# Transformer block: attention with rotary embedding, then top-4 mixture of experts

A Trainium2 kernel in Tile, and a series of changes to it. Each change is traced through the code, then its result is given.

The kernel runs attention on 512 tokens in `T` = 4 blocks of 128, then the output projection, a layer norm and a router, then 32 experts in the order that `PLAN` and the token counts set. Weights stream through `ring` and `ringb`, and `split_half` cuts them into `hi` and `lo` halves in the six slots per tag of `split`, which the PE multiplies. `scaled(t)` writes a normalised block to `hn` and to `h1d` in DRAM, from which indirect DMAs gather each expert's rows; `route(t)` picks four experts per token and `gates(t)` writes `G[:, t]`. Tile adds the semaphores from its access history, and `in_order()` also fixes each engine's order to the traced order inside its block. The pools of `pc` lie on the right side of SBUF, and `moe` and `mw` open after `pc` closes.

## The inputs

The reference program's inputs, by name, type and shape:

~~~text
x: float32 [1, 512, 1024]
positions: int32 [1, 512]
ln_in_g: float32 [1024]
ln_in_b: float32 [1024]
w_in: float32 [1, 1024, 1792]
b_in: float32 [1, 1792]
sinks: float32 [1, 8]
gn_g: float32 [1, 64]
gn_b: float32 [1, 64]
w_s: float32 [1, 8, 128, 128]
b_s: float32 [1, 8, 128]
w_out: float32 [1, 1024, 1024]
b_out: float32 [1, 1024]
ln1_g: float32 [1, 1024]
ln1_b: float32 [1, 1024]
w_router: float32 [1, 1024, 32]
b_router: float32 [1, 32]
w_gate_up: float32 [1, 32, 1024, 2048]
b_gate_up: float32 [1, 32, 2048]
w_down: float32 [1, 32, 1024, 1024]
b_down: float32 [1, 32, 1024]
ln2_g: float32 [1, 1024]
ln2_b: float32 [1, 1024]
~~~

## The kernel

This version passes the check below. Parts that the changes do not touch are left out, as marked.

~~~python
import math
from contextlib import ExitStack, contextmanager
import numpy as np
import concourse.bass as bass
import concourse.tile as tile
from concourse import mybir
from concourse._compat import with_exitstack
from concourse.masks import make_identity
F32 = mybir.dt.float32
F32R = mybir.dt.float32r
BF = mybir.dt.bfloat16
I32 = mybir.dt.int32
U32 = mybir.dt.uint32
U8 = mybir.dt.uint8
AF = mybir.ActivationFunctionType
OP = mybir.AluOpType
AX = mybir.AxisListType
PSUM = bass.MemoryType.PSUM
P = 128
D = 1024
S = 512
T = S // P
KT = D // P
HD = 64
NQ = 8
NKV = 2
E = 32
TOPK = 4
EPS = 1e-5
ALPHA = 2.0 ** 0.25
SEED = 1597463007.0 - 4194304.0
MAGIC = 12582912.0
NEG = -1e30
NRING_A = 3
NRING_B = 4
NSPLIT = 6
FM = 23
NPOOL = 6
PRE = 0
F1 = 3
F2 = 5
LOOK = 4
INV_FREQ = [float(v) for v in np.float32(500000.0) ** (-np.arange(0, 16, 2, dtype=np.float32) / np.float32(16))]
def _bits(v, n):
    m, e = math.frexp(v)
    return math.ldexp(round(math.ldexp(m, n)), e - n)
# ... lines 47 to 56 left out
PIF = 3.1415925
PLAN = "L SS SS X SS SS X SS SS " + "L " * 13 + "SS SS"
@with_exitstack
def kernel_body(ctx: ExitStack, tc: tile.TileContext, x, pos, gb_in, w_in, b_in, sinks,
# ... lines 61 to 63 left out
    def rows(ap, n):
        return bass.AP(tensor=ap.tensor, offset=ap.offset, ap=[[0, P], [1, n]])
    const = ctx.enter_context(tc.tile_pool(name="const", bufs=1))
    ring = ctx.enter_context(tc.tile_pool(name="ring", bufs=NRING_A, reuse_waits="tile"))
    split = ctx.enter_context(tc.tile_pool(name="split", bufs=NSPLIT))
    dram = ctx.enter_context(tc.tile_pool(name="dram", bufs=1, space=bass.MemoryType.DRAM))
    h1d = dram.tile([S, D], F32, name="h1d")
    keep = ctx.enter_context(tc.tile_pool(name="keep", bufs=1))
    late = ExitStack()
    psp = ExitStack()
    ps = [psp.enter_context(tc.tile_pool(name="psp", bufs=1, space=PSUM))]
    def ps_pair(tag):
        return ps[0].tile([P, 2, 512], F32, name=tag)
    def ps_one():
        return ps[0].tile([P, 512], F32, name="accA", bufs=T)
    def ps_acc():
        return ps[0].tile([P, 2, 512], F32, name="acc", bufs=3)
    def ps_m():
        return ps[0].tile([P, 512], F32, name="misc", bufs=2)
    rings = [(ring, NRING_A)]
    turn = [0]
    def ring_tile(shape):
        if len(rings) == 1:
            return ring.tile(shape, F32, name="raw")
        i = turn[0]
        turn[0] = (i + 1) % (NRING_A + NRING_B)
        return rings[0 if i < NRING_A else 1][0].tile(shape, F32, name="raw")
    def load_w(src):
        raw = ring_tile([P, 4, 512])
        nc.sync.dma_start(out=raw, in_=src)
        return raw
    last = {}
    @contextmanager
    def in_order():
        traced = nc.cur_bb.bb.instructions
        n = len(traced)
        yield
        for i in traced[n:]:
            if i.engine in last:
                tc.add_manual_dep(i, last[i.engine].name, mybir.DependencyInfo(
                    mybir.DependencyClass.NoSync, mybir.DependencyReason.DATA), reason="in_order")
            last[i.engine] = i
    lo_turn = [0, 1 << 30, 3]
    def split_half(src, eng=None):
        hi = split.tile([P, 2, 512], F32R, name="hi")
        lo = split.tile([P, 2, 512], F32R, name="lo")
        nc.scalar.copy(out=hi, in_=src)
        lo_turn[0] += 1
        late_ = lo_turn[0] - lo_turn[1]
        eng = eng or nc.gpsimd if eng or 0 <= lo_turn[0] - FM < NPOOL or (lo_turn[0] % 5 in (1, 3) if late_ < 0 else late_ == lo_turn[2]) else nc.vector
        eng.tensor_sub(lo, src, hi)
        return hi, lo
    class Stream:
        def __init__(self):
            self.raw, self.parts, self.taken, self.done = [], {}, 0, 0
        def add(self, raw):
            self.raw.append(raw)
        def ahead(self, eng=None):
            raw = self.raw[self.done // 2]
            self.parts[self.done] = split_half(raw[:, 2 * (self.done % 2):2 * (self.done % 2) + 2], eng)
            self.done += 1
        def take(self, look=LOOK, eng=None):
            q = self.taken
            self.taken += 1
            while self.done <= q + look and self.done < 2 * len(self.raw):
                self.ahead(eng)
            return self.parts.pop(q)
    stream = Stream()
    def neg_rsqrt(pool, dst, src, shape, scale, tag, vec=None):
        w = pool.tile([P, 3] + shape, F32, name=tag, bufs=2)
        a, y, z = w[:, 0], w[:, 1], w[:, 2]
        vec = vec or nc.vector
        vec.tensor_scalar(a, src, scale / 2, EPS / 2, op0=OP.mult, op1=OP.add)
        vec.tensor_scalar(y.bitcast(I32), a.bitcast(I32), -0.5, SEED, op0=OP.mult, op1=OP.add)
        for it in range(3):
            if shape == [1]:
# ... lines 140 to 147 left out
    def finish(pool, mv, n):
        rb = pool.tile([P, 2, n], F32, name="rb%d" % n, bufs=2)
        neg_rsqrt(pool, rb[:, 0], mv[:, :, 1], [n], 1.0, "nr%d" % n)
        nc.vector.tensor_mul(rb[:, 1], mv[:, :, 0], rb[:, 0])
        nc.vector.tensor_scalar(rb[:, 0], rb[:, 0], -1.0, None, op0=OP.mult)
        return rb[:, 0], rb[:, 1]
    ident = const.tile([P, P], F32)
    make_identity(nc, ident)
    hn = keep.tile([P, T, D], F32, name="hn")
    with ExitStack() as pc:
        def rpool(stack, name, bufs):
            return stack.enter_context(tc.tile_pool(name=name, bufs=bufs, side="right", reuse_waits="tile"))
        pw = rpool(pc, "pw", 1)
        wk = rpool(pc, "wk", 2)
        pi = pc.enter_context(ExitStack())
        pin = rpool(pi, "pin", 1)
# ... lines 164 to 167 left out
        gbt = pst.tile([16, P], F32, name="gbt")
        post = pst.tile([P, T], I32, name="post")
# ... lines 170 to 177 left out
        ones = pst.tile([P, P], F32, name="ones")
        nc.gpsimd.memset(ones, 1.0)
        mlow = pin.tile([P, P], F32, name="mlow")
        nc.gpsimd.affine_select(out=mlow, in_=ones, pattern=[[1, P]], compare_op=OP.is_ge, fill=0.0,
                                base=0, channel_multiplier=-1)
        mup = pin.tile([P, P], F32, name="mup")
        nc.gpsimd.affine_select(out=mup, in_=ones, pattern=[[-1, P]], compare_op=OP.is_gt, fill=0.0,
                                base=0, channel_multiplier=1)
        msel = pin.tile([P, P], U8, name="msel")
        tril = pin.tile([P, P], F32, name="tril")
# ... lines 188 to 190 left out
        inv = pst.tile([P, 8], F32, name="inv")
        for i in range(8):
            nc.gpsimd.memset(inv[:, i:i + 1], INV_FREQ[i])
        raw_kv = ring.tile([P, 4, 512], F32, name="raw")
# ... lines 195 to 197 left out
        bin_t = pin.tile([P, 768], F32, name="bin")
        nc.sync.dma_start(out=bin_t, in_=rows(b_in, 768))
        bg_raw = pst.tile([33, D], F32, name="bgr")
# ... lines 201 to 204 left out
        sink_t = pin.tile([P, NQ], F32, name="sink")
        bst = pin.tile([P, NQ], F32, name="bst")
        gng = pin.tile([P, HD], F32, name="gng")
        gnb = pin.tile([P, HD], F32, name="gnb")
        wst = pin.tile([P, NQ, P], F32, name="wst")
# ... lines 210 to 213 left out
        bo = pin.tile([P, D], F32, name="bo")
# ... lines 215 to 226 left out
        gb = pst.tile([P, 2, KT], F32, name="gb")
        nc.vector.tensor_copy(gb.rearrange("p a k -> p (a k)"), gbp[:, 0:16])
        tT = pw.tile([P, 2, KT, S], F32R, name="tT")
        def split_T(src_p, k):
            nc.scalar.copy(out=tT[:, 0, k], in_=src_p)
            nc.vector.tensor_sub(tT[:, 1, k], src_p, tT[:, 0, k])
        def three(o, t, k, hi, lo, first, last):
            a = tT[:, 0, k, t * P:(t + 1) * P]
            b = tT[:, 1, k, t * P:(t + 1) * P]
            nc.tensor.matmul(o, lhsT=a, rhs=hi, start=first, stop=False)
            nc.tensor.matmul(o, lhsT=a, rhs=lo, start=False, stop=False)
            nc.tensor.matmul(o, lhsT=b, rhs=hi, start=False, stop=last)
        st = {}
        def bn(t, j):
            if t not in st:
                st[t] = wk.tile([P, 2, 6], F32, name="st%d" % t, bufs=1)
            nc.vector.bn_stats(st[t][:, j], hn[:, t, j * 512:(j + 1) * 512])
        def norm_in(ts):
            mv = wk.tile([P, len(ts), 2], F32, name="mv%d" % len(ts))
            for j, t in enumerate(ts):
                nc.vector.bn_aggr(mv[:, j], st[t])
            r, b = finish(wk, mv, len(ts))
            for j, t in enumerate(ts):
                nc.vector.tensor_scalar(hn[:, t], hn[:, t], r[:, j:j + 1], b[:, j:j + 1], op0=OP.mult, op1=OP.add)
        def turn_in(ts, q, eng):
# ... lines 252 to 255 left out
            hf = pst.tile([P, kn, n * P], F32, name="hf%d" % n, bufs=2)
# ... lines 257 to 273 left out
        def query(t, q):
            hi, lo = wq[q]
            for j in range(2):
                k = 2 * q + j
                three(accq[t], t, k, hi[:, j], lo[:, j], k == 0, k == KT - 1)
        def keyval(t, q):
            hi, lo = (w.rearrange("p a b -> p (a b)").rearrange("p (k n) -> p k n", n=256) for w in wkv[q])
            for j in range(4):
                k = 4 * q + j
                three(akv[:, t], t, k, hi[:, j], lo[:, j], k == 0, k == KT - 1)
        NA = T * 8
        trm = pin.tile([P, 3, NA], F32, name="trm")
        def rotary():
            posf = pst.tile([P, T], F32, name="posf")
            nc.gpsimd.tensor_copy(posf, post)
            ang = pst.tile([P, T, 8], F32, name="ang")
# ... lines 290 to 292 left out
            mq = pst.tile([P, 4, NA], F32, name="mq")
            v = nc.gpsimd
            pr = pst.tile([P, 3, NA], F32, name="pr")
            def mul_add(a, n, c):
                p = pr if len(a.shape) == 3 else pr[:, 0]
                v.tensor_scalar(p, n, c, None, op0=OP.mult)
                v.tensor_add(a, a, p)
            def rnd(dst, src, scale):
                v.tensor_scalar(dst, src, scale, MAGIC, op0=OP.mult, op1=OP.add)
                v.tensor_scalar(dst, dst, -MAGIC, None, op0=OP.add)
# ... lines 303 to 310 left out
            nred = pst.tile([P, 3, NA], F32, name="nred")
            def reduce(a, n):
                rnd(n, a, 1.0 / PI2)
                for cc in (C1, C2, C3):
                    mul_add(a, n, -cc)
# ... lines 316 to 328 left out
        with in_order():
# ... lines 330 to 369 left out
            sc = pin.tile([P, 2, T, 8], F32, name="sc")
# ... lines 371 to 375 left out
            bg = pin.tile([33, D], F32R, name="bg")
            nc.scalar.copy(out=bg, in_=bg_raw)
            nc.vector.tensor_sub(bg[32:33], bg_raw[32:33], bg[32:33])
            oner = pin.tile([33, P], F32R, name="oner")
# ... lines 380 to 383 left out
        qk = pin.tile([P, T, 640], F32, name="qk")
        vt = pin.tile([P, T, 128], F32, name="vt")
        gu = pin.tile([P, T, 512], F32, name="gu")
        gv = pin.tile([P, T, 512], F32, name="gv")
        gvh = gv.rearrange("p t (h d) -> p t h d", d=HD)
        kT = att.tile([P, NKV, 2, S], F32R, name="kT")
        def rope(t0, c0, nh):
# ... lines 391 to 393 left out
            r = pin.tile([P, 4] + sh[1:], F32, name="rp%d" % nh)
# ... lines 395 to 401 left out
        def bias_q(t):
            nc.vector.tensor_add(qk[:, t, 0:512], accq[t], bin_t[:, 0:512])
        def bias_kv(t):
            nc.vector.tensor_add(qk[:, t, 512:640], akv[:, t, 0:128], bin_t[:, 512:640])
            nc.vector.tensor_add(vt[:, t], akv[:, t, 128:256], bin_t[:, 640:768])
# ... lines 407 to 449 left out
        def out_half(t, k, parts=None):
            hi, lo = (parts or first[1])[k % 4 // 2]
            three(first[0][t], t, k, hi[:, k % 2], lo[:, k % 2], k == 0, k == KT - 1)
        fill = gating()
        def run(n):
            for _ in range(n):
                next(fill, None)
        H, hT_ = {}, {}
        def heads(n):
            kh = att.tile([P, NKV, 2, 2, HD], F32R, name="kh")
# ... lines 460 to 463 left out
            qh = att.tile([P, NQ, 2, HD], F32R, name="qh")
# ... lines 465 to 468 left out
        def turn_k(n):
            khf = H[n][0].bitcast(F32)
            pt = ps_m()
            for g in range(NKV):
                for a in range(2):
                    i = g * 2 + a
                    nc.tensor.transpose(pt[:, i * P:(i + 1) * P], khf[:, g, a].rearrange("p a d -> p (a d)"), ident)
            nc.scalar.copy(out=kT[:, :, :, n * P:(n + 1) * P], in_=pt.rearrange("p (g a q) -> p g a q", g=2, a=2))
        def turn_q(n, g):
            qhf = H[n][1].bitcast(F32)
            pt = ps_m()
            for j in range(4):
                nc.tensor.transpose(pt[:, j * P:(j + 1) * P], qhf[:, g * 4 + j].rearrange("p a d -> p (a d)"), ident)
            qT = att.tile([P, 4, P], F32R, name="qT", bufs=2)
            nc.scalar.copy(out=qT, in_=pt.rearrange("p (h q) -> p h q", h=4))
            hT_[n, g] = qT
        A = {}
        empty = [att.tile([P, 4, P], F32, name="sb", bufs=2) for _ in range(2)]
        for sb in empty:
            nc.gpsimd.memset(sb, NEG)
        def scores(n, g):
# ... lines 490 to 495 left out
            if n:
                sb = att.tile([P, 4, P], F32, name="sb", bufs=2)
# ... lines 498 to 501 left out
        def largest(n, g):
            sp, sb = A[n, g]
            nc.vector.copy_predicated(sb, msel[:, None, :].to_broadcast([P, 4, P]), sp[:, :, P:256])
            sm = att.tile([P, 5, 4], F32, name="sm", bufs=2)
# ... lines 506 to 511 left out
        def exps(n, g):
            sb, sm = A[n, g]
            nc.scalar.activation(sm[:, 2], sm[:, 2], AF.Exp)
            for j in range(4):
                nc.scalar.activation(sb[:, j], sb[:, j], AF.Exp, bias=sm[:, 1, j:j + 1], scale=1.0,
                                     accum_out=sm[:, 3, j:j + 1])
        def turn_p(n, g):
# ... lines 519 to 523 left out
            pcur = att.tile([P, 4, P], F32, name="pcur", bufs=2)
            nc.vector.tensor_mul(pcur, ptv, mlow[:, None, :].to_broadcast([P, 4, P]))
            pprv = None
            if n:
                pprv = att.tile([P, 4, P], F32, name="pprv", bufs=2)
# ... lines 529 to 542 left out
        def weighted(n, g):
            po, sm = A.pop((n, g))
            nc.vector.tensor_tensor(qk[:, n, g * 256:(g + 1) * 256].rearrange("p (h d) -> p h d", d=HD),
                                    po[:, 0:256].rearrange("p (h d) -> p h d", d=HD),
                                    sm[:, 4, :, None].to_broadcast([P, 4, HD]), op=OP.mult)
        def gate_norm():
            gm = pin.tile([P, 2, T, NQ], F32, name="gm")
# ... lines 550 to 571 left out
        def residual_in():
            nc.vector.tensor_scalar(gbb, gbb, ALPHA, None, op0=OP.mult)
            nc.gpsimd.tensor_add(gbb[:, 1], gbb[:, 1], bo)
            yield
            for t in range(T):
                nc.gpsimd.tensor_mul(hn[:, t], hn[:, t], gbb[:, 0])
                nc.gpsimd.tensor_add(hn[:, t], hn[:, t], gbb[:, 1])
                yield
# ... lines 580 to 659 left out
        rt = ctx.enter_context(tc.tile_pool(name="rt", bufs=1, reuse_waits="tile"))
        ring_b = late.enter_context(tc.tile_pool(name="ringb", bufs=NRING_B, reuse_waits="tile"))
        rings.append((ring_b, NRING_B))
        wk2 = rpool(pc, "wk2", 2)
        l1 = [wk2.tile([P, D], F32, name="bc") for _ in range(2)]
# ... lines 665 to 667 left out
        wr = wk2.tile([P, KT, E], F32, name="wr", bufs=1)
        nc.sync.dma_start(out=wr, in_=w_router.rearrange("o (k p) e -> p (o k) e", p=P))
        lb = wk2.tile([KT, P], F32, name="lb", bufs=1)
        nc.sync.dma_start(out=lb, in_=ln1_b.rearrange("o (k p) -> (o k) p", p=P))
        brt = wk2.tile([P, E], F32, name="brt", bufs=1)
        nc.sync.dma_start(out=brt, in_=rows(b_router, E))
        wrh = wk2.tile([P, KT, 2, E], F32R, name="wrh", bufs=1)
# ... lines 675 to 677 left out
        def iota(tile_ap, n, base=0, cm=0):
            nc.gpsimd.iota(tile_ap, pattern=[[1, n]], base=base, channel_multiplier=cm,
                           allow_small_or_imprecise_dtypes=True)
        prow = rt.tile([P, 1], F32, name="prow")
        iota(prow, 1, cm=1)
        ie = rt.tile([P, E], F32, name="ie")
        iota(ie, E)
        slot1 = rt.tile([P, 2 * P], F32, name="slot1")
        nc.gpsimd.memset(slot1[:, 192:256], -1.0)
        iota(slot1[:, 0:192], 192, base=1)
        itok = rt.tile([P, S], F32, name="itok")
        iota(itok, S)
        oneb = rt.tile([P, P], BF, name="oneb")
        nc.gpsimd.memset(oneb, 1.0)
        before = rt.tile([P, P], BF, name="before")
        nc.gpsimd.affine_select(out=before, in_=oneb, pattern=[[1, P]], compare_op=OP.is_gt, fill=0.0,
                                base=0, channel_multiplier=-1)
        mhalf = rt.tile([P, 2, P], F32, name="mhalf")
        nc.gpsimd.memset(mhalf, 1.0)
        nc.gpsimd.memset(mhalf[:, 1, 64:P], 0.0)
        base = rt.tile([P, E], F32, name="base")
        nc.vector.tensor_scalar(base, ie, -1.0, float(E - 1), op0=OP.mult, op1=OP.add)
        nc.vector.memset(base[:, 0:1], 1.0e6)
        tmpc = rt.tile([P, 4], F32, name="tmpc")
# ... lines 702 to 708 left out
        zro = rt.tile([P, E], F32, name="zro")
        nc.gpsimd.memset(zro, 0.0)
        aux = rt.tile([P, T, E, 4], F32R, name="aux")
        aux0 = rt.tile([P, T, 4], F32R, name="aux0")
        tok = rt.tile([P, T, 2], F32R, name="tok")
# ... lines 714 to 717 left out
            nc.vector.tensor_scalar(tok[:, t], zro[:, 0:2], prow, float(t * P), op0=OP.add, op1=OP.add)
            nc.vector.tensor_scalar(aux0[:, t, 0:1], zro[:, 0:1], prow, float(t * P), op0=OP.add, op1=OP.add)
        two = wk2.tile([2 * E, E], F32, name="two", bufs=1)
        for j in range(2):
            nc.gpsimd.tensor_copy(two[j * E:(j + 1) * E], ident[j * E:(j + 1) * E, j * E:(j + 1) * E])
        bt = rt.tile([P, D], F32R, name="bt")
        braw = wk2.tile([P, D], F32, name="braw", bufs=1)
        for j in range(4):
            nc.sync.dma_start(out=braw[j * E:(j + 1) * E], in_=b_gu[0, :, j // 2 * D:j // 2 * D + D])
        sp2 = [stream.take(5 - q) for q in range(6)]
        G = keep.tile([P, T, E], F32, name="G")
        M2 = rt.tile([P, T, 4, E], BF, name="M2")
        M2f = rt.tile([P, T, E], F32, name="M2f")
        def hidden():
            return wk2.tile([P, KT, 2, P], F32R, name="hT", bufs=1)
        def router_bias():
            pt = ps_m()
            nc.tensor.transpose(pt[:, 0:KT], lb, ident[0:KT, 0:KT])
            lbT = wk2.tile([P, KT], F32, name="lbT", bufs=1)
            nc.vector.tensor_copy(lbT, pt[:, 0:KT])
            yield
            pt = ps_m()
            for k in range(KT):
                nc.tensor.matmul(pt[0:1, 0:E], lhsT=lbT[:, k:k + 1], rhs=wr[:, k], start=k == 0, stop=k == KT - 1)
            row = wk2.tile([1, E], F32, name="row", bufs=1)
            nc.vector.tensor_copy(row, pt[0:1, 0:E])
            yield
            pt = ps_m()
            nc.tensor.matmul(pt[:, 0:E], lhsT=mhalf[0:1, 0], rhs=row, start=True, stop=True)
            nc.vector.tensor_add(brt, brt, pt[:, 0:E])
            yield
        Q, L = {}, {}
        def second(t, ks):
            if t not in L:
                L[t] = ps_one() if t else ps_pair("accD")[:, 0]
            for k in ks:
                hi, lo = sp2[2 + k // 2]
                three(L[t], t, k, hi[:, k % 2], lo[:, k % 2], k == 0, k == KT - 1)
        def add(t, c):
            if t not in Q:
                Q[t] = wk2.tile([P, 4], F32, name="q1")
            h = hn[:, t, c * 512:(c + 1) * 512]
            a = L[t] if c else first[0][t]
            nc.vector.scalar_tensor_tensor(h, a, 1.0, h, op0=OP.mult, op1=OP.add, accum_out=Q[t][:, c:c + 1])
        def center(t):
            q = Q[t]
            nc.vector.tensor_scalar(q[:, 2:3], q[:, 0:1], q[:, 1:2], -1.0 / D, op0=OP.add, op1=OP.mult)
            junk = wk2.tile([P, D], BF, name="junk", bufs=1)
            nc.scalar.activation(junk, hn[:, t], AF.Square, bias=q[:, 2:3], scale=1.0, accum_out=q[:, 3:4])
            gm = L[t, "g"] = wk2.tile([P, D], F32, name="gm", bufs=1)
            for c in range(2):
                cs = slice(c * 512, c * 512 + 512)
                nc.vector.scalar_tensor_tensor(gm[:, cs], hn[:, t, cs], q[:, 2:3], l1[0][:, cs], op0=OP.add, op1=OP.mult)
            neg_rsqrt(wk, q[:, 3:4], q[:, 3:4], [1], 1.0 / D, "nr1", nc.gpsimd if t < T - 1 else nc.vector)
        def turn_h(t):
            hT = L[t, "h"] = hidden()
            for c in range(2):
                pt = ps_m()
                for j in range(4):
                    k = c * 4 + j
                    nc.tensor.transpose(pt[:, j * P:(j + 1) * P], L[t, "g"][:, k * P:(k + 1) * P], ident)
                pv = pt.rearrange("p (k q) -> p k q", k=4)
                ks = slice(c * 4, c * 4 + 4)
                nc.scalar.copy(out=hT[:, ks, 0], in_=pv)
                nc.vector.tensor_sub(hT[:, ks, 1], pv, hT[:, ks, 0])
        def logits(t):
            hT, pl = L[t, "h"], L[t]
            for k in range(KT):
                nc.tensor.matmul(pl[0:2 * E, 0:2 * P], lhsT=wrh[:, k].rearrange("p a e -> p (a e)"), rhs=hT[:, k],
                                 start=k == 0, stop=k == KT - 1)
            lt = wk.tile([2 * E, 2 * P], F32, name="lt")
            nc.scalar.copy(out=lt, in_=pl[0:2 * E, 0:2 * P])
            L[t, "t"] = lt
        def gather_logits(t):
            lt = L[t, "t"]
            pl = L[t, "l"] = ps_m()
            for j in range(2):
                nc.tensor.matmul(pl[:, 0:E], lhsT=lt[:, j * P:(j + 1) * P], rhs=two, start=j == 0, stop=j == 1)
        def scaled(t):
            r, g = Q[t][:, 3:4], L[t, "g"]
            if t < T - 1:
                nc.scalar.activation(hn[:, t], g, AF.Copy, scale=r)
                nc.gpsimd.tensor_add(hn[:, t], hn[:, t], l1[1])
            else:
                for c in range(2):
                    cs = slice(c * 512, (c + 1) * 512)
                    nc.vector.scalar_tensor_tensor(hn[:, t, cs], g[:, cs], r, l1[1][:, cs], op0=OP.mult, op1=OP.add)
            (nc.gpsimd if t < T - 1 else nc.scalar).dma_start(out=h1d[t * P:(t + 1) * P, :], in_=hn[:, t])
        def route(t):
            lg = wk.tile([P, E], F32, name="lg")
            nc.vector.scalar_tensor_tensor(lg, L[t, "l"][:, 0:E], Q[t][:, 3:4], brt, op0=OP.mult, op1=OP.add)
            m8 = wk.tile([P, 8], F32, name="m8")
            i8 = wk.tile([P, 8], U32, name="i8")
            tk = rt.tile([P, 4, 4], F32, name="tk%d" % (t % 2))
            nc.vector.max(out=m8, in_=lg)
            nc.vector.tensor_scalar(tk[:, 2, 0:1], m8[:, 0:1], -1.0, None, op0=OP.mult)
            nc.scalar.activation(tk[:, 1], m8[:, 0:4], AF.Exp, bias=tk[:, 2, 0:1], scale=1.0,
                                 accum_out=tk[:, 2, 1:2])
            nc.vector.max_index(i8, m8, lg)
            nc.vector.tensor_copy(tk[:, 0], i8[:, 0:4])
            eq = rt.tile([P, 4, E], F32, name="eq%d" % (t % 2))
            sh = [P, 4, E]
            nc.vector.tensor_tensor(eq, ie[:, None, :].to_broadcast(sh), tk[:, 0, :, None].to_broadcast(sh), op=OP.is_equal)
            nc.vector.reduce_sum(M2f[:, t], eq.rearrange("p j e -> p e j"), axis=AX.X)
            nc.vector.tensor_copy(M2[:, t, 0], M2f[:, t])
            L[t, "k"] = tk, eq
        def gates(t):
            tk, eq = L[t, "k"]
            sh = [P, 4, E]
            nc.vector.tensor_tensor(eq, eq, tk[:, 1, :, None].to_broadcast(sh), op=OP.mult)
            nc.vector.reduce_sum(G[:, t], eq.rearrange("p j e -> p e j"), axis=AX.X)
            nc.vector.reciprocal(tk[:, 2, 2:3], tk[:, 2, 1:2])
            nc.vector.tensor_scalar(G[:, t], G[:, t], tk[:, 2, 2:3], None, op0=OP.mult)
        pp = []
        def places(t):
            if not pp:
                pp.append(ps_pair("accD")[:, 0])
            o = pp[0][:, t * E:(t + 1) * E]
            for u in range(t):
                nc.tensor.matmul(o, lhsT=oneb, rhs=M2[:, u, 0], start=u == 0, stop=False)
        def place_own(t):
            nc.tensor.matmul(pp[0][:, t * E:(t + 1) * E], lhsT=before, rhs=M2[:, t, 0], start=t == 0, stop=True)
        rb = router_bias()
        with in_order():
            for t in range(T + 1):
                if t < T:
                    for k in range(4, KT):
                        out_half(t, k, sp2)
                    add(t, 0)
                if t == T:
                    for u in range(T):
                        places(u)
                        if u < T - 1:
                            place_own(u)
                if t:
                    turn_h(t - 1)
                if t < T:
                    second(t, range(0, 3))
                if t:
                    logits(t - 1)
                if t == T:
                    scaled(t - 1)
                if t == 0:
                    next(rb)
                if t < T:
                    second(t, range(3, 5))
                if t == 0:
                    next(rb)
                if t:
                    gather_logits(t - 1)
                    route(t - 1)
                if 1 < t <= T:
                    gates(t - 2)
                if t < T:
                    second(t, range(5, 7))
                if t == 0:
                    next(rb)
                if t < T:
                    second(t, range(7, 8))
                    add(t, 1)
                    center(t)
                if 0 < t < T:
                    scaled(t - 1)
                if t == 1:
                    nc.scalar.copy(out=bt, in_=braw)
                    for j in (1, 3):
                        nc.gpsimd.tensor_sub(bt[j * E:(j + 1) * E], braw[j * E:(j + 1) * E], bt[j * E:(j + 1) * E])
    moe = late.enter_context(tc.tile_pool(name="moe", bufs=1, reuse_waits="tile"))
    mw = late.enter_context(tc.tile_pool(name="mw", bufs=2, reuse_waits="tile"))
    words = plan.split()
    nx, nl, ns = words.count("X"), words.count("L"), 2 * words.count("SS")
    assert words[0] == "L" and nx + nl + ns == E
    nxt = {"X": 1, "L": 1 + nx, "SS": nx + nl}
    steps = []
    for i, w in enumerate(words):
        if i == 0:
            steps.append((0, "L", 0))
        elif w == "SS":
            steps += [(nxt[w], "S", 0), (nxt[w] + 1, "S", 1)]
            nxt[w] += 2
        else:
            steps.append((nxt[w], w, 0))
            nxt[w] += 1
    cap = [0] * E
    for r, w, _ in steps:
        cap[r] = {"X": 192, "L": 128, "S": 64}[w]
    XT, XG, SL, YH = {}, {}, {}, {}
    u0 = (0, 0, False)
    tab = moe.tile([P, 3, T, E], F32R, name="tab")
    tabf = tab.bitcast(F32)
    oh0 = rt.tile([P, T, P], F32R, name="oh0")
    with in_order():
        place_own(T - 1)
        pv = pp[0][:, 0:T * E].rearrange("p (t e) -> p t e", e=E)
        v0 = rt.tile([P, T], F32, name="v0")
        nc.vector.scalar_tensor_tensor(v0, pv[:, :, 0], 1.0, M2f[:, :, 0], op0=OP.add, op1=OP.mult)
        for t in range(T):
            nc.vector.tensor_scalar(oh0[:, t], slot1[:, 0:P], v0[:, t:t + 1], None, op0=OP.is_equal)
        pi0 = ps_m()
        for t in range(T):
            nc.tensor.matmul(pi0[:, 0:2], lhsT=oh0[:, t], rhs=tok[:, t], start=t == 0, stop=t == T - 1)
        idx0 = rt.tile([P, 1], I32, name="idx0")
        nc.vector.tensor_copy(idx0, pi0[:, 0:1])
        xg0 = rt.tile([P, D], F32, name="xg0")
        nc.gpsimd.indirect_dma_start(out=xg0, out_offset=None, in_=h1d,
                                     in_offset=bass.IndirectOffsetOnAxis(ap=idx0[:, :1], axis=0))
        XG[u0] = xg0
        gates(T - 1)
        nc.vector.scalar_tensor_tensor(tab[:, 0], pv, 1.0, M2f, op0=OP.add, op1=OP.mult)
    nc.vector.tensor_copy(tab[:, 1], G)
    nc.vector.tensor_sub(tab[:, 2], G, tab[:, 1])
    nc.vector.tensor_copy(aux0[:, :, 1:3], tabf[:, 1:3, :, 0].rearrange("p a t -> p t a"))
    psp.close()
    ps[0] = ctx.enter_context(tc.tile_pool(name="ps", bufs=1, space=PSUM, reuse_waits="tile"))
    vpos = moe.tile([P, T, E], F32, name="vpos")
    perm = moe.tile([P, E], F32, name="perm")
    permr = moe.tile([E, E], F32R, name="permr")
    order = keep.tile([1, E], I32, name="order")
    over = keep.tile([1, E + 1], I32, name="over")
    god = dram.tile([P, T, E], F32, name="god")
    def routing():
        nc.vector.tensor_copy(M2[:, :, 1:4], M2[:, :, 0:1].to_broadcast([P, T, 3, E]))
        pc_ = ps_m()
        for t in range(T):
            nc.tensor.matmul(pc_[:, 0:1], lhsT=M2[:, t].rearrange("p a e -> p (a e)"), rhs=oneb[:, 0:1],
                             start=t == 0, stop=t == T - 1)
        pr_ = ps_m()
        for t in range(T):
            nc.tensor.matmul(pr_[:, 0:E], lhsT=oneb, rhs=M2[:, t, 0], start=t == 0, stop=t == T - 1)
        cc = moe.tile([P, 2], F32, name="cc")
        nc.vector.tensor_copy(cc[:, 0:1], pc_[:, 0:1])
        nc.vector.scalar_tensor_tensor(cc[:, 1:2], cc[:, 0:1], float(E), tmpc[:, 2:3], op0=OP.mult, op1=OP.add)
        rowk = moe.tile([P, E], F32, name="rowk")
        nc.vector.scalar_tensor_tensor(rowk, pr_[:, 0:E], float(E), base, op0=OP.mult, op1=OP.add)
        nc.vector.tensor_scalar(rowk, rowk, cc[:, 1:2], None, op0=OP.is_gt)
        nc.vector.reduce_sum(cc[:, 0:1], rowk, axis=AX.X)
        nc.vector.tensor_scalar(perm, ie, cc[:, 0:1], None, op0=OP.is_equal)
        nc.vector.tensor_copy(permr, perm[0:E])
        po_ = ps_m()
        nc.tensor.matmul(po_[0:1, 0:E], lhsT=prow[0:E], rhs=perm[0:E], start=True, stop=True)
        nc.vector.tensor_copy(order, po_[0:1, 0:E])
    def tables():
        trt = mw.tile([E, 3, S], F32R, name="y")
        for j in range(3):
            pg = ps_m()
            for t in range(T):
                nc.tensor.transpose(pg[0:E, t * P:(t + 1) * P], tabf[:, j, t], ident)
            nc.vector.tensor_copy(trt[:, j], pg[0:E])
            yield
        pg = ps_m()
        for j in range(3):
            for t in range(T):
                nc.tensor.matmul(pg[:, (j * T + t) * E:(j * T + t + 1) * E], lhsT=trt[:, j, t * P:(t + 1) * P],
                                 rhs=permr, start=True, stop=True)
        pv = pg[:, 0:3 * T * E].rearrange("p (j t e) -> p j t e", j=3, t=T)
        nc.vector.tensor_copy(vpos, pv[:, 0])
        for j in range(2):
            nc.vector.tensor_copy(aux[:, :, :, 1 + j], pv[:, 1 + j])
        yield
        capr = mw.tile([P, E], F32, name="capr", bufs=1)
        nc.gpsimd.memset(capr, 64.0)
        nc.gpsimd.memset(capr[:, 0:1 + nx + nl - 1], 128.0)
        if nx:
            nc.gpsimd.memset(capr[:, 1:1 + nx], 192.0)
        gover = mw.tile([P, T, E], F32, name="sh", bufs=1)
        nc.vector.tensor_tensor(gover, vpos, capr[:, None, :].to_broadcast([P, T, E]), op=OP.is_gt)
        ovs = mw.tile([P, E], F32, name="capr2", bufs=1)
        nc.vector.reduce_sum(ovs, gover.rearrange("p t e -> p e t"), axis=AX.X)
        pg = ps_m()
        nc.tensor.matmul(pg[0:1, 0:E], lhsT=slot1[:, 0:1], rhs=ovs, start=True, stop=True)
        nc.vector.tensor_copy(over[:, 0:E], pg[0:1, 0:E])
        ovt = mw.tile([1, 1], F32, name="ovt", bufs=1)
        nc.vector.reduce_sum(ovt, pg[0:1, 0:E], axis=AX.X)
        nc.vector.tensor_copy(over[:, E:E + 1], ovt)
        gsum = mw.tile([P, T, E], F32, name="oh", bufs=1)
        nc.gpsimd.tensor_add(gsum, aux.bitcast(F32)[:, :, :, 1], aux.bitcast(F32)[:, :, :, 2])
        nc.gpsimd.tensor_mul(gover, gover, gsum)
        nc.gpsimd.dma_start(out=god, in_=gover)
        yield
    def residual():
        wdn = mw.tile([3 * E, S], F32R, name="sh", bufs=1)
        braw = mw.tile([3 * E, D], F32, name="sg")
        for j in range(3):
            nc.gpsimd.dma_start(out=braw[j * E:(j + 1) * E], in_=b_dn[0])
        bdn = mw.tile([3 * E, D], F32R, name="y")
        nc.scalar.copy(out=bdn, in_=braw)
        nc.vector.tensor_sub(bdn[E:E2], braw[E:E2], bdn[E:E2])
        gl = mw.tile([P, T, 3, E], F32, name="oh", bufs=1)
        for j, a in enumerate((1, 1, 2)):
            nc.gpsimd.tensor_copy(gl[:, :, j], tabf[:, a])
        pg = ps_m()
        for t in range(T):
            nc.tensor.transpose(pg[0:3 * E, t * P:(t + 1) * P], gl[:, t].rearrange("p a e -> p (a e)"), ident)
        nc.vector.tensor_copy(wdn, pg[0:3 * E])
        for t in range(T):
            for c in range(2):
                pg = ps_m()
# ... lines 1015 to 1022 left out
    def expert(i):
        r = steps[i][0]
        if i == 0:
            return 0
        if r not in regs:
            regs[r] = nc.sync.value_load(order[0:1, r:r + 1], min_val=0, max_val=E - 1)
        return regs[r]
# ... lines 1030 to 1041 left out
    def fetch_cols(i, c):
        raw = ring_tile([P, 4, 512])
        for j in range(2):
            src = dnv[0, bass.ds(expert(i), 1), 2 + j].rearrange("o p (q d) -> p (o q) d", q=2)
            nc.sync.dma_start(out=raw[:, 2 * j:2 * j + 2], in_=src[:, :, c * 512:(c + 1) * 512])
        stream.add(raw)
    def prep(u):
        r, off, pair = u
        oh = mw.tile([P, T, P], F32R, name="oh", bufs=1)
        wq = 64 if pair and not off else P
        for q in range(P // wq):
            for t in range(T):
                nc.vector.tensor_scalar(oh[:, t, q * wq:(q + 1) * wq], slot1[:, off:off + wq],
                                        vpos[:, t, r + q:r + q + 1], None, op0=OP.is_equal)
        yield
        pa = ps_m()
        na = 4 * (P // wq)
        for t in range(T):
            nc.tensor.matmul(pa[:, 0:na], lhsT=oh[:, t],
                             rhs=aux[:, t, r:r + na // 4].rearrange("p r a -> p (r a)"),
                             start=t == 0, stop=t == T - 1)
        sl = mw.tile([P, 4], F32, name="sl", bufs=5)
        idx = mw.tile([P, 1], I32, name="idx", bufs=2)
# ... lines 1065 to 1067 left out
        nc.vector.tensor_add(sl[:, 1:2], sl[:, 1:2], sl[:, 2:3])
        nc.vector.tensor_copy(idx, sl[:, 0:1])
        SL[u] = sl
        xg = mw.tile([P, D], F32, name="xg", bufs=1)
        nc.gpsimd.indirect_dma_start(out=xg, out_offset=None, in_=h1d,
                                     in_offset=bass.IndirectOffsetOnAxis(ap=idx[:, :1], axis=0))
        XG[u] = xg
        yield
    def prep_t(u):
        pair = u[2]
        xg = XG.pop(u)
        xT = mw.tile([P, KT, 2, P], F32R, name="xT")
        XT[u] = xT
        for c in range(2):
            pt = ps_m()
            for j in range(4):
                k = c * 4 + j
                nc.tensor.transpose(pt[:, j * P:(j + 1) * P], pick(xg, k), ident)
            split_pair(xT, c, pt, pair)
            yield
    def pick(ap, k):
        a = (k // 2) * 2 * P + k % 2
        return ap[:, a:a + 2 * P - 1:2]
# ... lines 1091 to 1101 left out
    def scatter(u):
        sh = mw.tile([P, S], F32R, name="sh", bufs=1)
# ... lines 1104 to 1126 left out
    def drain(g):
        for _ in g:
            pass
    def drain_all():
        while side:
            drain(side.pop(0)[0])
    def chain(gs):
        for g in gs:
            yield from g
    def units(i):
        r, w, m = steps[i]
        if w == "X":
            return [(r, 0, False), (r, P, True)]
        if w == "L":
            return [(r, 0, False)]
        return [(r - m, 0, True)]
    def mms(outs, src, pair, hs, ls, first, last):
        for o, h, l in zip(outs, hs, ls):
            st = src[0]
            nc.tensor.matmul(o, lhsT=st, rhs=h, start=first, stop=False)
            nc.tensor.matmul(o, lhsT=st, rhs=l, start=False, stop=last and pair)
        if not pair:
            for o, h in zip(outs, hs):
                nc.tensor.matmul(o, lhsT=src[1], rhs=h, start=False, stop=last)
    routing()
    pa0 = ps_m()
    for t in range(T):
        nc.tensor.matmul(pa0[:, 0:4], lhsT=oh0[:, t], rhs=aux0[:, t], start=t == 0, stop=t == T - 1)
    SL[u0] = mw.tile([P, 4], F32, name="sl", bufs=5)
    nc.vector.tensor_copy(SL[u0][:, 0:3], pa0[:, 0:3])
# ... lines 1157 to 1159 left out
    NS = len(steps)
# ... lines 1161 to 1169 left out
    def fetch_next():
        if todo:
            i, j = todo.pop(0)
            if i < NS - 1 or j < 10:
                fetch(i, j)
            else:
                fetch_cols(i, j - 10)
# ... lines 1177 to 1179 left out
    def begin(i):
        r, w, m = steps[i]
        us = units(i)
        sels = {}
        for pair in sorted({u[2] for u in us}):
            sels[pair] = mw.tile([P, P], F32R, name="sel%d" % pair, bufs=1)
            nc.vector.tensor_scalar(sels[pair], mhalf[:, int(pair)], perm[:, r:r + 1], None, op0=OP.mult)
        state[i] = dict(us=us, sels=sels, pend=[], hT={}, dn=None)
# ... lines 1188 to 1190 left out
    def load_group(u):
        n = groups.index(u)
        if u not in XG:
            yield from prep(u)
            yield 6
        yield from prep_t(u)
        if n + 1 < len(groups):
            yield from prep(groups[n + 1])
# ... lines 1199 to 1212 left out
    def swiglu(i, accs, c):
        r, w, m = steps[i]
        st = state[i]
        for u, acc in zip(st["us"], accs):
            pair = u[2]
            n_ = 64 if pair else P
            g = mw.tile([P, 2, 512], F32, name="sg")
# ... lines 1220 to 1229 left out
            def tr(u=u, g=g, pair=pair, n_=n_):
# ... lines 1231 to 1234 left out
                d = [mw.tile([P, 4, P], F32R, name="hT%d" % c, bufs=3) for _ in range(1 if pair else 2)]
# ... lines 1236 to 1284 left out
    def settle(left=0):
        while len(scat) > left:
            ent = scat.pop(0)
            if ent in side:
                side.remove(ent)
                drain(ent[0])
    def output(i, u, a, y, c, end=False):
        m = steps[i][2]
        h = slice(0, P)
        if u[2]:
            h, o = slice(m * 64, m * 64 + 64), slice(64 - m * 64, 128 - m * 64)
            if end:
                ys = mw.tile([P, 1, 512], F32, name="sg")
            else:
                ys = mw.tile([P, 1, 512], F32, name="ys", bufs=1)
# ... lines 1300 to 1305 left out
    def y_tile(i, u):
        if steps[i][1:] != ("S", 1):
            settle(1)
            YH[u] = mw.tile([P, 2, 2, 512], F32R, name="y")
        return YH[u]
# ... lines 1311 to 1320 left out
    def norm_params():
        gb2 = ring.tile([P, 4, 512], F32, name="raw").rearrange("p a b -> p (a b)").rearrange("p (a d) -> p a d", d=D)
        nc.sync.dma_start(out=gb2[:, 0], in_=rows(ln2_g, D))
        nc.sync.dma_start(out=gb2[:, 1], in_=rows(ln2_b, D))
        nc.gpsimd.tensor_scalar(gb2[:, 0], gb2[:, 0], -1.0, None, op0=OP.mult)
        return gb2
    def norm_out(sums, gb2):
        q = rt.tile([P, 2, T], F32, name="q2")
        zs = [ring.tile([P, 4, 512], F32, name="raw") for _ in range(2)]
# ... lines 1330 to 1335 left out
        for ts in ((0, 1), (2, 3)):
# ... lines 1337 to 1339 left out
            r = q[:, 1, ts[0]:ts[0] + 2]
            neg_rsqrt(rt, r, r, [2], 1.0 / D, "nrz")
            if not ts[0]:
                nc.vector.tensor_mul(q[:, 0, 0:1], q[:, 0, 0:1], q[:, 1, 0:1])
# ... lines 1344 to 1351 left out
    def ending():
# ... lines 1353 to 1359 left out
        sh = mw.tile([P, S], F32R, name="sh", bufs=1)
# ... lines 1361 to 1363 left out
        sums = rt.tile([P, T, 2], F32, name="sum2")
        def place(t, c):
            pt = ps_m()
            for j in range(2):
                nc.tensor.matmul(pt, lhsT=sh[0:n, t * P:(t + 1) * P], rhs=y[0:n, j, c], start=j == 0, stop=j == 1)
            h = hn[:, t, c * 512:(c + 1) * 512]
            nc.vector.scalar_tensor_tensor(h, pt, 1.0, h, op0=OP.mult, op1=OP.add, accum_out=sums[:, t, c:c + 1])
# ... lines 1371 to 1406 left out
    with tc.If(some > 0), ExitStack() as po:
        ob = po.enter_context(tc.tile_pool(name="ob", bufs=1))
        ow = po.enter_context(tc.tile_pool(name="ow", bufs=2))
        xa = ob.tile([P, 2, KT, S], F32R, name="xa")
        ha = ob.tile([P, 2, KT, S], F32R, name="ha")
        for t in range(T):
            xt = ow.tile([P, D], F32, name="xt")
# ... lines 1414 to 1421 left out
        with tc.For_i(0, E, 1) as rv:
            more = nc.values_load(over[0:1, bass.ds(rv, 1)], min_val=0, max_val=S)
            with tc.If(more > 0):
                ev = nc.sync.value_load(order[0:1, bass.ds(rv, 1)], min_val=0, max_val=E - 1)
                gcol = ow.tile([P, T], F32, name="gcol")
                nc.sync.dma_start(out=gcol, in_=god[:, :, bass.ds(rv, 1)].rearrange("p t o -> p (t o)"))
                def dense(src, c, k, raw_src, accs):
                    raw = ow.tile([P, 512], F32, name="raw2")
                    nc.sync.dma_start(out=raw.rearrange("p (g j) -> p g j", j=raw_src.shape[-1]), in_=raw_src)
                    hi = ow.tile([P, 512], F32R, name="hi2")
                    lo = ow.tile([P, 512], F32R, name="lo2")
# ... lines 1433 to 1440 left out
                for c in range(4):
                    br = ow.tile([P, 2, 256], F32, name="br")
# ... lines 1443 to 1447 left out
                    for t in range(T):
                        g = ow.tile([P, 2, 256], F32, name="g2")
# ... lines 1450 to 1469 left out
        sums = ob.tile([P, T, 2], F32, name="sums")
        nc.vector.reduce_sum(sums, hn.rearrange("p t (c d) -> p t c d", c=2), axis=AX.X)
        norm_out(sums, norm_params())
_OUT = (1, 512, 1024)
# ... lines 1474 to 1485 left out
def kernel(**inputs):
# ... lines 1487 to 1490 left out
    for name, a in _layout(inputs).items():
        arrays[f"in_{name}_dram"] = a
        args.append(nc.dram_tensor(f"in_{name}_dram", a.shape, mybir.dt.from_np(a.dtype), kind="ExternalInput").ap())
    args.append(nc.dram_tensor("out_0_dram", _OUT, F32, kind="ExternalOutput").ap())
# ... lines 1495 to 1499 left out
~~~

## The check

Each version is built for the chip and then run in the instruction-level simulator with its race detector on. The run must end, and the outputs must be finite and agree with the reference within bounds. A version can fail by a data race (a PSUM bank conflict among them), a semaphore race, a deadlock, NaN or inf, wrong values, a read of memory that it has not written, or a refusal by the build. The simulator fills memory that was never written with NaN and refuses most reads of bytes that still belong to an earlier tile. Tile gives a tile its slot at its first write; tiles of one tag take their slots in the order in which the code first writes them, while other ready work may be reordered; a deadlock over slots is found when the kernel is built.

## Change 1, to the kernel above

~~~diff
--- before.py
+++ after.py
@@ -866,8 +866,8 @@
                 if t:
                     gather_logits(t - 1)
                     route(t - 1)
-                if 1 < t <= T:
-                    gates(t - 2)
+                if t == T:
+                    scaled(t - 1)
                 if t < T:
                     second(t, range(5, 7))
                 if t == 0:
~~~

The change replaces the loop's `gates(t - 2)` call with a call of `scaled(t - 1)` at `t == T`, keeping the earlier `scaled` calls. Two things are to be checked: whether running `scaled(T - 1)` twice leaves `hn[:, T - 1]` and its `h1d` rows with the same values, and whether every `G[:, t]` is written before `tab` is built from `G`.

For `t` = 3 `scaled` takes its `else` branch: `hn[:, t, cs]` becomes `g[:, cs]` times `r` plus `l1[1][:, cs]`. It reads `gm`, `Q[3][:, 3:4]` and `l1[1]`, never the old `hn`. Between the two calls stand `gather_logits(3)` and `route(3)`, which write none of these. No later `center` replaces `gm`, so the second call computes the same values and stores them to `h1d` rows 384 to 511 again. Tile orders the rewrite of `hn` behind the first store, so this place holds.

`G` is `[P, T, E]` in `keep`, and a call `gates(t)` fills one slice of it, `G[:, t]`, through `reduce_sum` and a scaling in place. The loop's `gates(t - 2)` ran at `t` = 2, 3 and 4 and filled slices 0, 1 and 2. It is gone, and `gates(T - 1)` in the next block fills slice 3 alone.

Then `nc.vector.tensor_copy(tab[:, 1], G)` reads all 4 × 32 = 128 columns per partition. 96 of them were never written, and the simulator refuses this read of `G`; on a chip, leftover bytes would become gate weights.

Verdict: it reads memory that it has not written, or goes out of bounds.

Result: the version read memory that it had not written, or went out of bounds.

~~~text
RuntimeError: Attempt to read data for sbuf tensor G_1618 (id: 191) accessed memory that's partially uninitialized
~~~

## Change 2, to the kernel above

~~~diff
--- before.py
+++ after.py
@@ -808,7 +808,7 @@
             nc.vector.scalar_tensor_tensor(lg, L[t, "l"][:, 0:E], Q[t][:, 3:4], brt, op0=OP.mult, op1=OP.add)
             m8 = wk.tile([P, 8], F32, name="m8")
             i8 = wk.tile([P, 8], U32, name="i8")
-            tk = rt.tile([P, 4, 4], F32, name="tk%d" % (t % 2))
+            tk = wk.tile([P, 4, 4], F32, name="tk")
             nc.vector.max(out=m8, in_=lg)
             nc.vector.tensor_scalar(tk[:, 2, 0:1], m8[:, 0:1], -1.0, None, op0=OP.mult)
             nc.scalar.activation(tk[:, 1], m8[:, 0:4], AF.Exp, bias=tk[:, 2, 0:1], scale=1.0,
~~~

The change allocates `tk` in `wk` under one rotating tag instead of two alternating names in `rt`, and leaves `eq` in `rt`. Two things are to be checked: whether each `tk` stays in its slot until its `gates` call although `route` runs one block ahead, and whether `gates(T - 1)` can read the last `tk` after `pc` closes and `moe` and `mw` open.

`wk` is opened by `rpool(pc, "wk", 2)`, so the tag `tk` has two slots. `route(b)` runs in iteration `t` = b + 1 and `gates(b)` in iteration b + 2, just after `route(b + 1)`. At that point two tiles live, those of blocks b and b + 1. `route(b + 2)` first writes `tk` in iteration b + 3, by a Vector `tensor_scalar`, and the reads of `gates(b)` are Vector instructions that `in_order()` puts before it. Two slots carry four blocks without a wait on later work.

`gates(T - 1)` comes in the second block, after `pc` closes, and the release of the last `tk` depends on it. Ahead of it on Vector are `v0`, four writes of `oh0` and `idx0`, all in `rt`, fed by `pp`, `M2f`, `slot1` and `pi0`. `xg0` is in `rt` as well. The block's one tile from `moe` is `tab`, whose first write is traced behind `gates(T - 1)`. Should `tab` or a later `mw` tile need the bytes of `tk`, it waits for a call in front of it, and that call waits for none of them.

Verdict: it passes the check.

Result: the version passed the check.

## Change 3, to the kernel above

~~~diff
--- before.py
+++ after.py
@@ -815,7 +815,7 @@
                                  accum_out=tk[:, 2, 1:2])
             nc.vector.max_index(i8, m8, lg)
             nc.vector.tensor_copy(tk[:, 0], i8[:, 0:4])
-            eq = rt.tile([P, 4, E], F32, name="eq%d" % (t % 2))
+            eq = wk.tile([P, 4, E], F32, name="eq")
             sh = [P, 4, E]
             nc.vector.tensor_tensor(eq, ie[:, None, :].to_broadcast(sh), tk[:, 0, :, None].to_broadcast(sh), op=OP.is_equal)
             nc.vector.reduce_sum(M2f[:, t], eq.rearrange("p j e -> p e j"), axis=AX.X)
~~~

The change allocates `eq` in `wk` under one rotating tag instead of two alternating names in `rt`, and leaves `tk` in `rt`. Two things are to be checked: whether `gates(T - 1)` can read and overwrite the last `eq` after `pc` closes without `moe` or `mw` tiles needing its bytes earlier in Vector order, and whether `wk` holds enough `eq` slots for `route` running ahead of `gates`.

In the second `in_order()` block Vector runs `v0`, four writes of `oh0`, `idx0`, then `gates(T - 1)`. The first three names are tiles of `rt`, and so is `xg0`; their inputs `pp`, `M2f`, `slot1` and `tok` are outside `pc`. `gates(T - 1)` multiplies `eq` in place and reduces it into `G[:, 3]`, and the release of `eq` depends on those instructions although `pc` has closed. `tab` of `moe` is first written behind them. A `moe` or `mw` tile that takes the bytes of `eq` thus waits for work already in front of it, and that work needs no such tile.

`eq` has two slots, from `rpool(pc, "wk", 2)`, of 4 × 32 × 4 = 512 bytes each. In iteration `t`, `route(t - 1)` writes one through the `is_equal` comparison, then `gates(t - 2)` finishes the older one. So blocks `t - 1` and `t - 2` are alive together, and the write for block `t` comes in iteration `t + 1`, after that `gates`. All of these are Vector instructions in traced order, so a slot is free whenever `route` asks for one.

Verdict: it passes the check.

Result: the version passed the check.
